# A change to a kernel

A Trainium2 kernel in Tile. Each change is traced through the code before it is run; then its result is given, and at the end why.

## The inputs

From the reference program:

~~~python
D_MODEL = 2048
BATCH = 1
SEQ = 256
DEPTH = 2
N_MIXERS = 2
N_A = (DEPTH + 1) // 2
N_B = DEPTH // 2
CHUNK = 128
A_WIDTH = D_MODEL
A_GROUPS = 16
A_GROUP_DIM = A_WIDTH // A_GROUPS
B_HEADS = 16
B_HEAD_DIM = D_MODEL // B_HEADS
Q_BLOCK = 128
FFN_HIDDEN = ((-(-8 * D_MODEL // 3) + 255) // 256) * 256
N_MOD = 6
EPS = 1e-6
kernel_name = "hybrid_sgu_fox_adaln_trunk"
_drawn_inputs = setup_inputs
def setup_inputs(seed: int = 0) -> dict:
    key = jax.random.key(seed)
    ks = jax.random.split(key, 24)
    D, F_H, AW = D_MODEL, FFN_HIDDEN, A_WIDTH
    nrm = lambda k, shape, s: jax.random.normal(k, shape, jnp.float32) * s
    x = nrm(ks[0], (BATCH, SEQ, D), 1.0)
    c = nrm(ks[1], (BATCH, D), 1.0)
    ada_w = nrm(ks[2], (DEPTH, D, N_MOD * D), 0.5 * D ** -0.5)
    ada_b = nrm(ks[3], (DEPTH, N_MOD * D), 0.02)
    norm_mix_g = 1.0 + nrm(ks[4], (DEPTH, D), 0.02)
    norm_ffn_g = 1.0 + nrm(ks[5], (DEPTH, D), 0.02)
    a_w_in = nrm(ks[6], (N_A, D, 2 * AW), D ** -0.5)
    a_b_in = nrm(ks[7], (N_A, 2 * AW), 0.02)
    a_ln_g = 1.0 + nrm(ks[8], (N_A, AW), 0.02)
    a_ln_b = nrm(ks[9], (N_A, AW), 0.02)
    a_w_s = nrm(ks[10], (N_A, A_GROUPS, CHUNK, CHUNK), CHUNK ** -0.5)
    a_b_s = 1.0 + nrm(ks[11], (N_A, A_GROUPS, CHUNK), 0.02)
    a_w_out = nrm(ks[12], (N_A, AW, D), AW ** -0.5)
    b_w_qkv = nrm(ks[13], (N_B, D, 3 * D), D ** -0.5)
    b_w_f = nrm(ks[14], (N_B, D, B_HEADS), 0.5 * D ** -0.5)
    b_w_in = jnp.concatenate([b_w_qkv, b_w_f], axis=-1)
    b_b_f = jax.random.uniform(ks[15], (N_B, B_HEADS), jnp.float32, 1.0, 6.0)
    b_w_out = nrm(ks[16], (N_B, D, D), D ** -0.5)
    ffn_w_gate = nrm(ks[17], (DEPTH, D, F_H), D ** -0.5)
    ffn_w_up = nrm(ks[18], (DEPTH, D, F_H), D ** -0.5)
    ffn_w_down = nrm(ks[19], (DEPTH, F_H, D), F_H ** -0.5)
    final_g = 1.0 + nrm(ks[20], (D,), 0.02)
    return {"x": x, "c": c, "ada_w": ada_w, "ada_b": ada_b,
            "norm_mix_g": norm_mix_g, "norm_ffn_g": norm_ffn_g,
            "a_w_in": a_w_in, "a_b_in": a_b_in, "a_ln_g": a_ln_g, "a_ln_b": a_ln_b,
            "a_w_s": a_w_s, "a_b_s": a_b_s, "a_w_out": a_w_out,
            "b_w_in": b_w_in, "b_b_f": b_b_f, "b_w_out": b_w_out,
            "ffn_w_gate": ffn_w_gate, "ffn_w_up": ffn_w_up, "ffn_w_down": ffn_w_down,
            "final_g": final_g}
def setup_inputs(seed=0):
    import zlib
    import numpy as np
    out = dict(_drawn_inputs(seed))
    spreads = {}
    factors = {'norm_mix_g': 8.0,
     'norm_ffn_g': 6.686,
     'a_b_in': 8.0,
     'a_ln_g': 8.0,
     'a_ln_b': 8.0,
     'a_b_s': 8.0,
     'final_g': 2.874}
    for name, (base, spread) in spreads.items():
        noise = np.random.default_rng([zlib.crc32(name.encode()), seed]).standard_normal(out[name].shape)
        drawn = base * np.exp(spread * noise) if base else spread * noise
        out[name] = __import__('jax').numpy.asarray(drawn.astype(out[name].dtype))
    for name, factor in factors.items():
        out[name] = (out[name] * factor).astype(out[name].dtype)
    return out
~~~

## The kernel

This version passes the check below.

~~~python
from contextlib import ExitStack
import concourse.bass as bass
import concourse.tile as tile
from concourse import mybir
from concourse._compat import with_exitstack
from concourse.masks import make_identity
F32 = mybir.dt.float32
F32R = mybir.dt.float32r
AF = mybir.ActivationFunctionType
ALU = mybir.AluOpType
AX = mybir.AxisListType
PSUM = bass.MemoryType.PSUM
DRAM = bass.MemoryType.DRAM
P = 128
D = 2048
T = 256
KT = D // P
FH = 5632
FG = FH // 512
NB = T // P
HEADS = 16
EPS = 1e-6
NEG = -3.0e38
SCALE = 1.0 / float(128.0**0.5)
SH1, SC1, G1, SH2, SC2, G2 = range(6)
@with_exitstack
def trunk_kernel(
    ctx: ExitStack,
    tc: tile.TileContext,
    x,
    c,
    ada_w,
    ada_b,
    norm_mix_g,
    norm_ffn_g,
    a_w_in,
    a_b_in,
    a_ln_g,
    a_ln_b,
    a_w_s,
    a_b_s,
    a_w_out,
    b_w_in,
    b_b_f,
    b_w_out,
    ffn_w_gate,
    ffn_w_up,
    ffn_w_down,
    final_g,
    out,
):
    nc = tc.nc
    const = ctx.enter_context(tc.tile_pool(name="const", bufs=1))
    hpool = ctx.enter_context(tc.tile_pool(name="hpool", bufs=4))
    mgp = ctx.enter_context(tc.tile_pool(name="mgp", bufs=4))
    rawp = ctx.enter_context(tc.tile_pool(name="rawp", bufs=5))
    hlp = ctx.enter_context(tc.tile_pool(name="hlp", bufs=4))
    accp = ctx.enter_context(tc.tile_pool(name="accp", bufs=2))
    tmp = ctx.enter_context(tc.tile_pool(name="tmp", bufs=1))
    small = ctx.enter_context(tc.tile_pool(name="small", bufs=4))
    psm = ctx.enter_context(tc.tile_pool(name="psm", bufs=6, space=PSUM))
    psx = ctx.enter_context(tc.tile_pool(name="psx", bufs=2, space=PSUM))
    dram = ctx.enter_context(tc.tile_pool(name="dram", bufs=1, space=DRAM))
    def misc():
        return psx.tile([P, 512], F32, tag="misc", name="misc")
    rows = mgp.tile([P, 16, P], F32, tag="mg", name="rows")
    rows_a, rows_b, rows_c = rows[:96, 0, :], [rows[:96, 1 + i, :] for i in range(2)], rows[:32, 3, :]
    c_row = rows[:16, 4, :]
    def rows_of(v):
        return v.rearrange("o (b p) -> (o b) p", p=P)
    ident = const.tile([P, P], F32, name="ident")
    make_identity(nc, ident)
    nc.sync.dma_start(out=c_row, in_=rows_of(c))
    xt = [mgp.tile([P, D], F32, tag="mg", name="xt") for _ in range(NB)]
    for t in range(NB):
        nc.sync.dma_start(out=xt[t], in_=x[0, P * t : P * t + P, :])
    for r0, n, v in (
        (0, 32, norm_mix_g),
        (32, 32, norm_ffn_g),
        (64, 16, a_b_in[:, 0:D]),
        (80, 16, final_g.rearrange("(o d) -> o d", o=1)),
    ):
        nc.gpsimd.dma_start(out=rows_a[r0 : r0 + n, :], in_=rows_of(v))
    for i in range(2):
        nc.gpsimd.dma_start(out=rows_b[i], in_=rows_of(ada_b[i : i + 1]))
    for i, v in enumerate((a_ln_g, a_ln_b)):
        nc.gpsimd.dma_start(out=rows_c[16 * i : 16 * i + 16, :], in_=rows_of(v))
    bf_col = const.tile([HEADS, 1], F32, name="bf_col")
    nc.gpsimd.dma_start(out=bf_col, in_=b_b_f.rearrange("o h -> h o"))
    fold = const.tile([P, P], F32, name="fold")
    nc.vector.tensor_reduce(
        out=fold[:, :32], in_=ident.rearrange("p (a j) -> p j a", a=4), axis=AX.X, op=ALU.add
    )
    for a in range(1, 4):
        nc.vector.tensor_copy(out=fold[:, 32 * a : 32 * a + 32], in_=fold[:, :32])
    ones = const.tile([P, P], F32, name="ones")
    nc.vector.memset(ones, 1.0)
    eps_col = const.tile([P, 1], F32, name="eps_col")
    nc.vector.memset(eps_col, EPS)
    cact = const.tile([P, KT], F32, name="cact")
    nc.scalar.activation(out=cact[:, 0:1], in_=eps_col, func=AF.Silu)
    pt = misc()
    nc.tensor.transpose(out=pt[:, :16], in_=c_row, identity=ident[:16, :16])
    nc.scalar.activation(out=cact, in_=pt[:, :16], func=AF.Silu)
    cols = const.tile([P, 96], F32, name="cols")
    cols = const.tile([P, 96], F32, name="cols")
    ln_cols = const.tile([P, 32], F32, name="ln_cols")
    lng_col, lnb_col = ln_cols[:, 0:16], ln_cols[:, 16:32]
    gain_mix = [cols[:, 16 * i : 16 + 16 * i] for i in range(2)]
    gain_ffn = [cols[:, 32 + 16 * i : 48 + 16 * i] for i in range(2)]
    bu_col = cols[:, 64:80]
    fg_col = cols[:, 80:96]
    mod = [const.tile([P, 96], F32, name=f"mod{i}") for i in range(2)]
    acol = [[const.tile([P, KT], F32, name=f"acol{i}_{j}") for j in range(2)] for i in range(2)]
    def table(dst, src):
        n = src.shape[0]
        pt = banks(1)[0]
        nc.tensor.transpose(out=pt[:, :n], in_=src, identity=ident[:n, :n])
        nc.vector.tensor_copy(out=dst, in_=pt[:, :n])
    ada_v = [ada_w[i].rearrange("(kt p) (v n) -> p kt v n", p=P, n=D) for i in range(2)]
    ada_acc = {}
    in_bank = [True]
    lo_last, paced = [], []
    summing = []
    places = []
    def ada_chunk(layer, v, b0, q):
        raw = places.pop(0) if places else rawp.tile([P, 4, 512], F32, tag="raw", name="raw")
        nc.sync.dma_start(
            out=raw, in_=ada_v[layer][:, 4 * q : 4 * q + 4, v, P * b0 : P * b0 + 512]
        )
        if q == 0:
            ada_acc[0] = (
                misc() if in_bank[0] else accp.tile([P, 512], F32, tag="acc", name="acc"),
                in_bank[0],
            )
        acc, banked = ada_acc[0]
        for k in range(4):
            kt = 4 * q + k
            if (layer, v, b0) in on_pe:
                with ExitStack() as order:
                    if behind:
                        order.enter_context(tc.issue_after(behind[-1].ins))
                    nc.tensor.matmul(
                        acc[32 * k : 32 * k + 32, :], lhsT=cact32[:, kt, :], rhs=raw[:, k, :],
                        start=(q == 0), stop=(q == 3), skip_group_check=True,
                    )
                continue
            with ExitStack() as order:
                if paced:
                    order.enter_context(tc.issue_after(lo_last[-2].ins))
                if kt == 0:
                    nc.vector.tensor_scalar(
                        out=acc, in0=raw[:, k, :], scalar1=cact[:, 0:1], scalar2=None,
                        op0=ALU.mult,
                    )
                else:
                    nc.vector.scalar_tensor_tensor(
                        out=acc, in0=raw[:, k, :], scalar=cact[:, kt : kt + 1], in1=acc,
                        op0=ALU.mult, op1=ALU.add,
                    )
        if q == 3:
            ada_sum(layer, v, b0, acc, banked)
    def ada_sum(layer, v, b0, acc, banked):
        red = small.tile([P, 4], F32, tag="red", bufs=2, name="red")
        if (layer, v, b0) in on_pe:
            kept = accp.tile([P, 512], F32, tag="acc", name="kept")
            summing[:] = [nc.scalar.copy(out=kept, in_=acc)]
            pt = misc()
            for b in range(4):
                nc.tensor.matmul(
                    pt[:, b : b + 1], lhsT=kept[:, P * b : P * b + P], rhs=ones[:, 0:1],
                    start=True, stop=True,
                )
            nc.vector.tensor_add(
                out=mod[layer][:, 16 * v + b0 : 16 * v + b0 + 4],
                in0=pt[:, 0:4], in1=mod[layer][:, 16 * v + b0 : 16 * v + b0 + 4],
            )
            return ada_col(layer, v, b0)
        if banked:
            kept = accp.tile([P, 512], F32, tag="acc", name="kept")
            nc.scalar.copy(out=kept, in_=acc)
            acc = kept
        pt = misc()
        for b in range(4):
            bs = slice(P * b, P * b + P)
            nc.tensor.transpose(out=pt[:, bs], in_=acc[:, bs], identity=ident)
        for b in range(4):
            junk = tmp.tile([P, T], F32, tag="t", bufs=5, name="junk")
            nc.scalar.activation(
                out=junk[:, :P], in_=pt[:, P * b : P * b + P], func=AF.Identity,
                accum_out=red[:, b : b + 1],
            )
        dst = mod[layer][:, 16 * v + b0 : 16 * v + b0 + 4]
        nc.vector.tensor_add(out=dst, in0=dst, in1=red)
        ada_col(layer, v, b0)
    def ada_col(layer, v, b0):
        dst = mod[layer][:, 16 * v + b0 : 16 * v + b0 + 4]
        half, what = divmod(v, 3)
        if what == 1:
            s = slice(b0, b0 + 4)
            nc.vector.scalar_tensor_tensor(
                out=acol[layer][half][:, s], in0=dst, scalar=1.0,
                in1=(gain_mix, gain_ffn)[half][layer][:, s], op0=ALU.add, op1=ALU.mult,
            )
        ready.add((layer, v, b0))
    on_pe = {(0, v, b) for v in (SH1, SC1) for b in range(0, KT, 4)}
    cact32 = const.tile([P, KT, 32], F32, name="cact32")
    nc.vector.memset(cact32, 0.0)
    nc.vector.tensor_copy(out=cact32[:, :, 0:1], in_=cact.rearrange("p (k o) -> p k o", o=1))
    ready = set()
    ada_todo = [
        (layer, v, b0, q)
        for layer in range(2) for half in range(2)
        for v, b0 in [(3 * half + w, b) for b in range(0, KT, 4) for w in range(2)]
        + [(3 * half + 2, b) for b in range(0, KT, 4)]
        for q in range(4)
    ]
    pump_at = [0.0]
    def ada_next():
        if ada_todo:
            ada_chunk(*ada_todo.pop(0))
    def pump(n):
        pump_at[0] += n
        while pump_at[0] >= 1.0:
            pump_at[0] -= 1.0
            ada_next()
    behind = []
    def whole_sets():
        while ada_todo and ada_todo[0][3]:
            ada_next()
    def between(last, rest):
        if not ada_todo:
            return
        if not rest:
            on_pe.add(ada_todo[0][:3])
        behind[:] = [last]
        for _ in range(3 if rest else 1):
            ada_next()
        behind.clear()
    def need(layer, v, b0):
        while (layer, v, b0) not in ready:
            ada_next()
    n_split = [0, 2]
    def split(out_hi, out_lo, src, eng=None):
        nc.scalar.copy(out=out_hi, in_=src)
        n_split[0] += 1
        if eng is None:
            eng = nc.gpsimd if n_split[0] % n_split[1] == 0 else nc.vector
        ins = eng.tensor_sub(out=out_lo, in0=src, in1=out_hi.bitcast(F32))
        if eng is nc.vector:
            lo_last.append(ins)
    hold = []
    def wchunk(view, k0, nk, c0):
        raw = rawp.tile([P, 4, 512], F32, tag="raw", name="raw")
        nc.sync.dma_start(out=raw[:, :nk, :], in_=view[:, k0 : k0 + nk, c0 : c0 + 512])
        parts = []
        for a in range(0, nk, 2):
            n = min(2, nk - a)
            hi = hlp.tile([P, 2, 512], F32R, tag="hi", name="hi")
            lo = hlp.tile([P, 2, 512], F32R, tag="lo", name="lo")
            with ExitStack() as order:
                behind, eng = hold.pop(0) if hold else ((), None)
                for ins in behind:
                    order.enter_context(tc.issue_after(ins.ins))
                split(hi[:, :n, :], lo[:, :n, :], raw[:, a : a + n, :], eng)
            parts.append((k0 + a, n, hi, lo))
        return parts
    last_mm, ada_first = [], [True]
    def mm_a(ps, parts, xs, first, last, fused=True, order="p"):
        steps = [(k0 + k, hi[:, k, :], lo[:, k, :]) for k0, n, hi, lo in parts for k in range(n)]
        if order == "p":
            runs = [(j, steps[a : a + 2]) for a in range(0, len(steps), 2) for j in range(4)]
        elif order == "k":
            runs = [(j, [st]) for st in steps for j in range(4)]
        else:
            runs = [(j, steps) for j in range(4)]
        for j, some in runs:
            js = slice(P * j, P * j + P)
            for kt, hi, lo in some:
                x, o, start = xs(kt), ps[j][:, 0:T], kt == first
                if fused:
                    nc.tensor.matmul(ps[j], lhsT=hi[:, js], rhs=x, start=start, stop=False)
                else:
                    nc.tensor.matmul(o, lhsT=hi[:, js], rhs=x[:, 0:T], start=start, stop=False)
                    nc.tensor.matmul(o, lhsT=hi[:, js], rhs=x[:, T:], start=False, stop=False)
                last_mm[:] = [
                    nc.tensor.matmul(
                        o, lhsT=lo[:, js], rhs=x[:, 0:T], start=False, stop=(kt == last)
                    )
                ]
    def mm_b(ps, parts, xs, first, last, fused=True, order="p"):
        for k0, n, hi, lo in parts:
            for t in range(NB):
                for k in range(n):
                    kt = k0 + k
                    xh = xs(kt)[:, P * t : P * t + P]
                    xl = xs(kt)[:, T + P * t : T + P * t + P]
                    nc.tensor.matmul(ps[t], lhsT=xh, rhs=hi[:, k, :], start=(kt == first), stop=False)
                    nc.tensor.matmul(ps[t], lhsT=xh, rhs=lo[:, k, :], start=False, stop=False)
                    last_mm[:] = [
                        nc.tensor.matmul(
                            ps[t], lhsT=xl, rhs=hi[:, k, :], start=False, stop=(kt == last)
                        )
                    ]
    def banks(n):
        return [psm.tile([P, 512], F32, tag="mm", name="mm") for _ in range(n)]
    def proj(
        mm, nbank, view, c0, xs, k0=0, k1=KT, rate=0.0, fused=True, head=False, tail=False,
        prep=None, also=None,
    ):
        ps = banks(nbank)
        for k in range(k0, k1, 4):
            if prep and k > k0:
                prep(k)
            parts = wchunk(view, k, min(4, k1 - k), c0)
            order = "k" if head and k == k0 else "j" if tail and k + 4 >= k1 else "p"
            mm(ps, parts, xs, k0, k1 - 1, fused, order)
            if not tail:
                behind[:] = last_mm if ada_first else []
                pump(rate)
                behind.clear()
                ada_first.clear()
            if also:
                also((k - k0) // 4)
        return ps
    def summed(ps):
        s = tmp.tile([P, T], F32, tag="t", bufs=5, name="us")
        nc.scalar.copy(out=s, in_=ps[:, T:])
        nc.vector.tensor_add(out=s, in0=ps[:, 0:T], in1=s)
        return s
    xT = const.tile([P, KT, T], F32, name="xT")
    ssq = const.tile([P, T], F32, name="ssq")
    rstd = const.tile([P, T], F32, name="rstd")
    def add_square(kt):
        if kt == 0:
            return ssq, nc.scalar.activation(out=ssq, in_=xT[:, kt, :], func=AF.Square)
        sq = tmp.tile([P, T], F32, tag="t", bufs=5, name="sq")
        ins = nc.scalar.activation(out=sq, in_=xT[:, kt, :], func=AF.Square)
        if kt < KT - 1:
            nc.gpsimd.tensor_add(out=ssq, in0=ssq, in1=sq)
        return sq, ins
    def rsqrt(y, ms, n, width):
        parts = y.shape[0]
        h = tmp.tile([P, T], F32, tag="t", bufs=5, name="nwt0")[:parts, :width]
        t = tmp.tile([P, T], F32, tag="t", bufs=5, name="nwt1")[:parts, :width]
        first = nc.scalar.activation(
            out=y, in_=ms, func=AF.Abs_reciprocal_sqrt, bias=eps_col[:parts], scale=1.0 / n
        )
        nc.vector.tensor_scalar(
            out=h, in0=ms, scalar1=-0.5 / n, scalar2=-0.5 * EPS, op0=ALU.mult, op1=ALU.add
        )
        nc.vector.tensor_mul(out=t, in0=y, in1=y)
        nc.vector.tensor_mul(out=t, in0=t, in1=h)
        last = nc.vector.scalar_tensor_tensor(
            out=y, in0=t, scalar=1.5, in1=y, op0=ALU.add, op1=ALU.mult
        )
        return first, last
    def load_table(func, after):
        nc.scalar.activation(out=rstd[:, 0:1], in_=after, func=func)
    def norm(sq, stt, square):
        between(last_mm[0], False)
        pn = misc()
        nc.tensor.matmul(pn[:, :T], lhsT=ones, rhs=ssq, start=True, stop=False)
        done = nc.tensor.matmul(pn[:, :T], lhsT=ones, rhs=sq, start=False, stop=True)
        between(done, True)
        table, newton = rsqrt(rstd, pn[:, :T], D, T)
        return [((stt, square), nc.vector), ((newton, table), nc.vector)]
    def head_start(first, prep):
        made = prep(0)
        hold[:] = first + [(made, nc.vector), (made, nc.vector)]
    def split_into(dst, src):
        nc.scalar.copy(out=dst[:, 0:T], in_=src)
        nc.vector.tensor_sub(out=dst[:, T:], in0=src, in1=dst[:, 0:T].bitcast(F32))
    scaled = []
    def modulate(h, k0, n, a, sh):
        ys = {}
        with tc.manual_schedule(engines={nc.vector.engine}):
            for kt in range(k0, k0 + n + 1):
                if kt < k0 + n:
                    y = ys[kt] = tmp.tile([P, T], F32, tag="t", bufs=5, name="xr")
                    ins = nc.vector.scalar_tensor_tensor(
                        out=y, in0=xT[:, kt, :], scalar=a[:, kt : kt + 1], in1=rstd,
                        op0=ALU.mult, op1=ALU.mult,
                    )
                    if kt == k0:
                        scaled[:] = [ins]
                    hi = nc.scalar.activation(
                        out=h(kt)[:, 0:T], in_=y, func=AF.Identity, bias=sh[:, kt : kt + 1]
                    )
                if kt > k0:
                    p = kt - 1
                    lo = nc.vector.scalar_tensor_tensor(
                        out=h(p)[:, T:], in0=ys[p], scalar=sh[:, p : p + 1],
                        in1=h(p)[:, 0:T].bitcast(F32), op0=ALU.add, op1=ALU.subtract,
                    )
        return hi, lo
    def prepare(layer, half, h):
        def prep(k):
            n = 4
            need(layer, 3 * half + 1, k)
            return modulate(h, k, n, acol[layer][half], vec(layer, SH1 + 3 * half))
        return prep
    def vec(layer, v):
        return mod[layer][:, 16 * v : 16 * v + 16]
    def residual(ps, c0, gate, stats, fused=True):
        for j in range(4):
            kt = c0 // P + j
            for half in (ps[j][:, 0:T], ps[j][:, T:])[: 1 + fused]:
                stt = nc.vector.scalar_tensor_tensor(
                    out=xT[:, kt, :], in0=half, scalar=gate[:, kt : kt + 1], in1=xT[:, kt, :],
                    op0=ALU.mult, op1=ALU.add,
                )
            sq, square = add_square(kt) if stats else (None, None)
        return sq, stt, square
    def new_half(name, dtype=F32R):
        return hpool.tile([P, 8, 2 * T], dtype, tag="h", name=name)
    def new_h(name):
        halves = [new_half(name) for _ in range(2)]
        return lambda kt: halves[kt // 8][:, kt % 8, :]
    x_ss = const.tile([P, NB], F32, name="x_ss")
    x_rs = const.tile([P, NB], F32, name="x_rs")
    early = new_half("early", F32)
    places += [early[:, 0:4, :], early[:, 4:8, :]]
    u = [mgp.tile([P, 8, T], F32, tag="mg", name="u")]
    junk = u[0].rearrange("p a b -> p (a b)")
    for t in range(NB):
        nc.scalar.activation(
            out=junk, in_=xt[t], func=AF.Square, accum_out=x_ss[:, t : t + 1]
        )
    rsqrt(x_rs, x_ss, D, NB)
    def x_columns(k0, k1):
        for k in range(k0, k1, 2):
            pt = banks(1)[0]
            for b in range(2):
                for t in range(NB):
                    nc.tensor.transpose(
                        out=pt[:, T * b + P * t : T * b + P * t + P],
                        in_=xt[t][:, P * (k + b) : P * (k + b) + P],
                        identity=ident,
                    )
            nc.vector.tensor_copy(
                out=xT[:, k : k + 2, :], in_=pt.rearrange("p (b t) -> p b t", b=2)
            )
    def x_scale():
        pt = banks(1)[0]
        for t in range(NB):
            nc.tensor.matmul(
                pt[:, P * t : P * t + P], lhsT=x_rs[:, t : t + 1].to_broadcast([P, P]),
                rhs=ident, start=True, stop=True,
            )
        nc.vector.tensor_copy(out=rstd, in_=pt[:, :T])
    with tc.manual_schedule(engines={nc.tensor.engine}):
        x_columns(0, 8)
        ada_next()
        x_columns(8, 12)
        ada_next()
        x_columns(12, 16)
        table(cols, rows_a)
        table(ln_cols, rows_c)
        ada_next()
        x_scale()
        for i in range(2):
            table(mod[i], rows_b[i])
        warm = banks(1)[0]
        def busy(n):
            for _ in range(n):
                nc.tensor.matmul(
                    warm, lhsT=ident, rhs=cact32.rearrange("p a b -> p (a b)"), start=True,
                    stop=True,
                )
        for n in (1, 1, 2, 1, 0):
            ada_next()
            busy(n)
        busy(3)
    win_v = a_w_in[0].rearrange("(kt p) n -> p kt n", p=P)
    hA = new_h("hA")
    u.append(mgp.tile([P, 8, T], F32, tag="mg", name="u"))
    v = [mgp.tile([P, D], F32, tag="mg", name="v") for _ in range(NB)]
    vst = [const.tile([P, 4, 6], F32, name=f"vst{t}") for t in range(NB)]
    def uv_rate(k0, last):
        return (1.5, 0.95, 0.95, last)[k0 // 4]
    def v_group(cg, k0, nk):
        ps = proj(mm_b, NB, win_v, D + 512 * cg, hA, k0, k0 + nk, uv_rate(k0, 1.2))
        for t in reversed(range(NB)):
            s = slice(512 * cg, 512 * cg + 512)
            dst = v[t][:, s]
            nc.vector.tensor_add(out=dst, in0=ps[t], in1=v[t if k0 else 0][:, s])
            if k0 + nk == KT:
                nc.scalar.activation(out=dst, in_=dst, func=AF.Gelu)
                nc.vector.bn_stats(out=vst[t][:, cg, :], in_=dst)
    def u_group(cg, k0, nk):
        ps = proj(mm_a, 4, win_v, 512 * cg, hA, k0, k0 + nk, uv_rate(k0, 0.95), fused=False)
        for j in range(4):
            b = 4 * cg + j
            dst = u[b // 8][:, b % 8, :]
            if k0 == 0:
                nc.scalar.activation(
                    out=dst, in_=ps[j][:, 0:T], func=AF.Identity, bias=bu_col[:, b : b + 1]
                )
            else:
                nc.vector.tensor_add(out=dst, in0=ps[j][:, 0:T], in1=dst)
    prep = prepare(0, 0, hA)
    made = prep(0)
    pre = new_half("pre", F32).rearrange("p a b -> p (a b)").rearrange("p (a d) -> p a d", a=2)
    with tc.issue_after(made[0].ins):
        nc.scalar.dma_start(
            out=v[0], in_=a_b_in[0:1, D : 2 * D].rearrange("o n -> (o n)").partition_broadcast(P)
        )
        nc.scalar.dma_start(
            out=pre[:, 1, :],
            in_=a_b_s[0:1].rearrange("o g t -> (o g t)").partition_broadcast(P),
        )
        nc.scalar.dma_start(
            out=pre[:, 0, :].rearrange("t (g s) -> t g s", s=P),
            in_=a_w_s[0].rearrange("g t s -> t g s"),
        )
    hold[:] = [((summing[0], scaled[0]), nc.vector)] + [(made, nc.vector)] * 3
    for k0, nk in ((0, 4), (4, 4), (8, 4), (12, 4)):
        if k0 == 4:
            wst = pre[:, 0, :].rearrange("t (g s) -> t g s", s=P)
            nc.gpsimd.affine_select(
                out=wst, in_=wst, pattern=[[0, 16], [-1, P]], compare_op=ALU.is_ge,
                fill=0.0, base=0, channel_multiplier=1,
            )
            for g0 in range(0, 16, 4):
                pt = misc()
                for g in range(4):
                    nc.tensor.transpose(
                        out=pt[:, P * g : P * g + P], in_=wst[:, g0 + g, :], identity=ident
                    )
                gs = slice(P * g0, P * g0 + 512)
                nc.scalar.copy(out=pre[:, 0, gs], in_=pt)
                pt = misc()
                nc.tensor.matmul(pt, lhsT=ones, rhs=pre[:, 0, gs], start=True, stop=True)
                for g in range(4):
                    ps1 = slice(P * (g0 + g), P * (g0 + g) + P)
                    nc.vector.scalar_tensor_tensor(
                        out=pre[:, 1, ps1], in0=pt[:, P * g : P * g + P],
                        scalar=lnb_col[:, g0 + g : g0 + g + 1], in1=pre[:, 1, ps1],
                        op0=ALU.mult, op1=ALU.add,
                    )
        for cg in range(4):
            v_group(cg, k0, nk)
        if k0 + nk == KT:
            break
        for cg in range(4):
            if cg == 3:
                prep(k0 + nk)
            u_group(cg, k0, nk)
    vmv = const.tile([P, NB, 2], F32, name="vmv")
    vrs = const.tile([P, NB], F32, name="vrs")
    vsh = const.tile([P, NB], F32, name="vsh")
    def v_stats():
        for t in range(NB):
            nc.vector.bn_aggr(out=vmv[:, t, :], in_=vst[t])
        rsqrt(vrs, vmv[:, :, 1], 1.0, NB)
        nc.vector.scalar_tensor_tensor(
            out=vsh, in0=vmv[:, :, 0], scalar=-1.0, in1=vrs, op0=ALU.mult, op1=ALU.mult
        )
    def v_norm(a):
        for t in range(NB):
            s = slice(a, a + 512)
            nc.scalar.activation(
                out=v[t][:, s], in_=v[t][:, s], func=AF.Identity, scale=vrs[:, t : t + 1],
                bias=vsh[:, t : t + 1],
            )
    sv = new_half("sv", F32).rearrange("p a (g t) -> p (a g) t", t=T)
    bs = pre[:, 1, :].rearrange("p (g t) -> p g t", t=P)
    def sgu(g0):
        pt = banks(1)[0]
        for g in range(g0, g0 + 2):
            for t in range(NB):
                o = T * (g - g0) + P * t
                nc.tensor.matmul(
                    pt[:, o : o + P],
                    lhsT=v[t][:, P * g : P * g + P],
                    rhs=pre[:, 0, P * g : P * g + P],
                    start=True,
                    stop=True,
                )
        for g in range(g0, g0 + 2):
            nc.vector.scalar_tensor_tensor(
                out=sv[:, g, :].rearrange("p (n t) -> p n t", n=NB),
                in0=pt[:, T * (g - g0) : T * (g - g0) + T].rearrange("p (n t) -> p n t", n=NB),
                scalar=lng_col[:, g : g + 1],
                in1=bs[:, g : g + 1, :].to_broadcast([P, NB, P]),
                op0=ALU.mult,
                op1=ALU.add,
            )
    def ublock(b):
        return u[b // 8][:, b % 8, :]
    def gate_u(b):
        nc.scalar.activation(out=ublock(b), in_=ublock(b), func=AF.Gelu)
        nc.vector.tensor_mul(out=ublock(b), in0=ublock(b), in1=sv[:, b, :])
    for cg in range(4):
        u_group(cg, 12, 4)
        if cg == 0:
            v_stats()
            for a in range(0, D, 512):
                v_norm(a)
            continue
        g0, g1 = ((0, 4), (4, 8), (8, 16))[cg - 1]
        for g in range(g0, g1, 2):
            sgu(g)
        for b in range(g0, g1):
            gate_u(b)
    yB = new_h("yB")
    for b in range(KT):
        split_into(yB(b), ublock(b))
    def out_proj(view, src, layer, rate):
        for cg in range(4):
            end = cg == 3
            if end:
                need(layer, G1, 12)
                whole_sets()
                load_table(AF.Abs_reciprocal_sqrt, xT[:, 4, 0:1])
            ps = proj(
                mm_a, 4, view, 512 * cg, src, rate=rate, fused=not end, head=cg == 0, tail=end
            )
            need(layer, G1, 12)
            done = residual(ps, 512 * cg, vec(layer, G1), True, not end)
        return norm(*done)
    first = out_proj(a_w_out[0].rearrange("(kt p) n -> p kt n", p=P), yB, 0, 1.0)
    def ffn(layer, h, kgroups, krate, rate, last, first):
        gv, uv, dv = (
            w[layer].rearrange("(kt p) n -> p kt n", p=P)
            for w in (ffn_w_gate, ffn_w_up, ffn_w_down)
        )
        accs = [
            mgp.tile([P, 8, T], F32, tag="mg", name="gu")[:, :, :] for _ in range(min(kgroups, 4))
        ]
        if kgroups > 4:
            more = new_half("gu", F32).rearrange("p a (b t) -> p (a b) t", t=T)
            accs += [more[:, 8 * i : 8 * i + 8, :] for i in range(kgroups - 4)]
        half = new_half("m")
        def place(n):
            if n < 2:
                return half[:, 4 * n : 4 * n + 4, :]
            return mgp.tile([P, 4, 2 * T], F32R, tag="mg", name="m")
        ms = []
        prep = prepare(layer, 1, h)
        head_start(first, prep)
        for kg in range(4 if kgroups else 0):
            for gi in range(kgroups):
                for w, view in enumerate((gv, uv)):
                    if gi == kgroups - 1 and w == 0 and kg < 3:
                        prep(4 * kg + 4)
                    ps = proj(
                        mm_a, 4, view, 512 * gi, h, 4 * kg, 4 * kg + 4, krate,
                        fused=False, head=kg == gi == w == 0,
                    )
                    for j in range(4):
                        dst = accs[gi][:, 4 * w + j, :]
                        if kg == 0:
                            nc.scalar.copy(out=dst, in_=ps[j][:, 0:T])
                        else:
                            nc.vector.tensor_add(out=dst, in0=ps[j][:, 0:T], in1=dst)
                if kg < 3:
                    continue
                ms.append(place(gi))
                for j in range(4):
                    gate = accs[gi][:, j, :]
                    nc.scalar.activation(out=gate, in_=gate, func=AF.Silu)
                    f = tmp.tile([P, T], F32, tag="t", bufs=5, name="mf")
                    nc.gpsimd.tensor_mul(out=f, in0=gate, in1=accs[gi][:, 4 + j, :])
                    split_into(ms[gi][:, j, :], f)
        n_split[1] = 6
        for pi, (g0, g1) in enumerate(((0, KG), (KG, FG))):
            for g in range(g0, g1 if pi or not kgroups else 0):
                if g == g0:
                    ms.clear()
                m = place(g - g0)
                ms.append(m)
                sg = tmp.tile([P, 4, T], F32, tag="sg", name="sg")
                start = g == 0
                ps = proj(
                    mm_a, 4, gv, 512 * g, h, rate=rate, head=start, prep=prep if start else None
                )
                for j in range(4):
                    s = summed(ps[j])
                    nc.scalar.activation(out=sg[:, j, :], in_=s, func=AF.Silu)
                ps = proj(mm_a, 4, uv, 512 * g, h, rate=rate)
                for j in range(4):
                    s = summed(ps[j])
                    f = tmp.tile([P, T], F32, tag="t", bufs=5, name="mf")
                    nc.gpsimd.tensor_mul(out=f, in0=s, in1=sg[:, j, :])
                    split_into(m[:, j, :], f)
            for cg in range(4):
                end = pi == 1 and cg == 3
                if end:
                    need(layer, G2, 12)
                    whole_sets()
                    load_table(AF.Abs_reciprocal_sqrt, xT[:, 4, 0:1])
                ps = proj(
                    mm_a, 4, dv, 512 * cg, lambda kt: ms[kt // 4 - g0][:, kt % 4, :],
                    4 * g0, 4 * g1, rate=rate, fused=not end, tail=end,
                )
                need(layer, G2, 12)
                done = residual(ps, 512 * cg, vec(layer, G2), pi == 1, not end)
                if last and pi == 1:
                    finish(cg, *done)
        return done
    RATE = 0.5
    KG = 6
    paced.append(True)
    hA = new_h("hA")
    first = norm(*ffn(0, hA, KG, 0.78, RATE, False, first))
    bin_v = b_w_in[0].rearrange("(kt p) n -> p kt n", p=P)
    hA = new_h("hA")
    prep = prepare(1, 0, hA)
    head_start(first, prep)
    def forget_weights():
        fsc = mgp.tile([P, 8, T], F32, tag="mg", name="fsc")
        wf = fsc[:, 4, :].rearrange("p (k h) -> p k h", h=HEADS)
        nc.sync.dma_start(out=wf, in_=bin_v[:, :, 3 * D : 3 * D + HEADS])
        wx = mgp.tile([P, KT, P], F32R, tag="mg", name="wx")
        nc.gpsimd.memset(wx.bitcast(F32), 0.0)
        nc.scalar.copy(out=wx[:, :, 0:HEADS], in_=wf)
        nc.vector.tensor_sub(
            out=wx[:, :, 32 : 32 + HEADS], in0=wf, in1=wx[:, :, 0:HEADS].bitcast(F32)
        )
        return fsc, wx
    fsc, wx = forget_weights()
    in_bank[0] = False
    def forget():
        pf = misc()
        for kt in range(KT):
            nc.tensor.matmul(
                pf, lhsT=wx[:, kt, :], rhs=hA(kt), start=(kt == 0), stop=(kt == KT - 1)
            )
        fq = fsc[:64, 5, :]
        nc.scalar.copy(out=fq, in_=pf[:64, T:])
        nc.vector.tensor_add(out=fq, in0=pf[:64, 0:T], in1=fq)
        pf = misc()
        nc.tensor.matmul(pf[:32, 0:T], lhsT=fold[:64, 0:32], rhs=fq, start=True, stop=True)
        H = HEADS
        fz, fe, fs, fp = (fsc[:H, i, :] for i in range(4))
        nc.scalar.activation(out=fz, in_=pf[:H, 0:T], func=AF.Identity, bias=bf_col)
        nc.scalar.activation(out=fe, in_=fz, func=AF.Abs)
        nc.scalar.activation(out=fe, in_=fe, func=AF.Exp, scale=-1.0)
        nc.vector.tensor_scalar_add(out=fs, in0=fe, scalar1=2.0)
        nc.vector.reciprocal(out=fs, in_=fs)
        nc.vector.tensor_mul(out=fs, in0=fs, in1=fe)
        nc.vector.tensor_mul(out=fe, in0=fs, in1=fs)
        nc.vector.tensor_scalar(
            out=fp, in0=fe, scalar1=1.0 / 17, scalar2=1.0 / 15, op0=ALU.mult, op1=ALU.add
        )
        for d in (13, 11, 9, 7, 5, 3, 1):
            nc.vector.tensor_mul(out=fp, in0=fp, in1=fe)
            nc.vector.tensor_scalar_add(out=fp, in0=fp, scalar1=1.0 / d)
        nc.vector.scalar_tensor_tensor(
            out=fp, in0=fp, scalar=2.0, in1=fs, op0=ALU.mult, op1=ALU.mult
        )
        nc.vector.scalar_tensor_tensor(
            out=fz, in0=fz, scalar=0.0, in1=fp, op0=ALU.min, op1=ALU.subtract
        )
        nc.vector.memset(fe, 0.0)
        nc.vector.tensor_tensor_scan(
            out=fs, data0=fz, data1=fe, initial=0.0, op0=ALU.add, op1=ALU.add
        )
        f_dram = dram.tile([H, T], F32, name="f_dram")
        nc.sync.dma_start(out=f_dram, in_=fs)
        fcol = const.tile([P, NB, H], F32, name="fcol")
        pt = misc()
        for t in range(NB):
            nc.tensor.transpose(
                out=pt[:, H * t : H * t + H], in_=fs[:, P * t : P * t + P], identity=ident[:H, :H]
            )
        nc.vector.tensor_copy(
            out=fcol, in_=pt[:, : NB * H].rearrange("p (t h) -> p t h", t=NB)
        )
        return fcol, f_dram
    oB = new_h("oB")
    pair = [None]
    def weights(h, j, qk, fb, fcol):
        s_ps = misc()
        if j % 2 == 0:
            pair[0] = tmp.tile([P, 8, P], F32, tag="sg", name="s")
        s = pair[0][:, 4 * (j % 2) : 4 * (j % 2) + 4, :]
        nc.gpsimd.memset(s[:, 1, :], NEG)
        for t in range(NB):
            w = P * (t + 1)
            nc.tensor.matmul(
                s_ps[:, T * t : T * t + w],
                lhsT=qk[:, j, P * t : P * t + P],
                rhs=qk[:, 4 + j, 0:w],
                start=True,
                stop=True,
            )
        sf = s.rearrange("p a b -> p (a b)")
        for t in range(NB):
            w = P * (t + 1)
            nc.vector.scalar_tensor_tensor(
                out=sf[:, T * t : T * t + w],
                in0=s_ps[:, T * t : T * t + w],
                scalar=fcol[:, t, h : h + 1],
                in1=fb[:, j, 0:w],
                op0=ALU.add,
                op1=ALU.subtract,
            )
        nc.gpsimd.affine_select(
            out=s[:, 0::3, :], in_=s[:, 0::3, :], pattern=[[0, 2], [-1, P]],
            compare_op=ALU.is_ge, fill=NEG, base=0, channel_multiplier=1,
        )
        nm = small.tile([P, NB], F32, tag="nm", name="nm")
        nc.vector.tensor_reduce(
            out=nm, in_=s.rearrange("p (t a) b -> p t (a b)", t=NB), axis=AX.X, op=ALU.max,
            negate=True,
        )
        rs = small.tile([P, NB], F32, tag="rs", name="rs")
        for t in range(NB):
            w = P * (t + 1)
            nc.scalar.activation(
                out=sf[:, T * t : T * t + w], in_=sf[:, T * t : T * t + w], func=AF.Exp,
                bias=nm[:, t : t + 1], accum_out=rs[:, t : t + 1],
            )
        ri = small.tile([P, NB], F32, tag="ri", name="ri")
        nc.vector.reciprocal(out=ri, in_=rs)
        for t in range(NB):
            w = P * (t + 1)
            nc.vector.tensor_scalar_mul(
                out=sf[:, T * t : T * t + w], in0=sf[:, T * t : T * t + w],
                scalar1=ri[:, t : t + 1],
            )
        p_ps = misc()
        for i, b in enumerate((0, 2, 3)):
            nc.tensor.transpose(out=p_ps[:, P * i : P * i + P], in_=s[:, b, :], identity=ident)
        nc.scalar.copy(out=qk[:, j, :], in_=p_ps[:, 0:T])
        nc.scalar.copy(out=qk[:, 4 + j, 0:P], in_=p_ps[:, T : T + P])
    def weighted(h, j, qk, vt):
        o_ps = misc()
        vs = slice(P * j, P * j + P)
        nc.tensor.matmul(
            o_ps[:, 0:T], lhsT=vt[:, 0, vs], rhs=qk[:, j, :], start=True, stop=False
        )
        nc.tensor.matmul(
            o_ps[:, P:T], lhsT=vt[:, 1, vs], rhs=qk[:, 4 + j, 0:P], start=False, stop=True
        )
        split_into(oB(h), o_ps[:, 0:T])
    for g in range(4):
        qk = mgp.tile([P, 8, T], F32, tag="mg", name="qk")
        for w, (off, scale) in enumerate(((0, SCALE), (D, 1.0))):
            start = g == w == 0
            ps = proj(
                mm_a, 4, bin_v, off + 512 * g, hA, rate=RATE, head=start,
                prep=prep if start else None,
            )
            for j in range(4):
                s = tmp.tile([P, T], F32, tag="t", bufs=5, name="us")
                nc.scalar.mul(out=s, in_=ps[j][:, T:], mul=scale)
                nc.vector.scalar_tensor_tensor(
                    out=qk[:, 4 * w + j, :], in0=ps[j][:, 0:T], scalar=scale, in1=s,
                    op0=ALU.mult, op1=ALU.add,
                )
            if start:
                fcol, f_dram = forget()
        vf = mgp.tile([P, 8, T], F32, tag="mg", name="vf")
        vt = vf[:, 0:4, :].rearrange("p (t a) b -> p t (a b)", t=NB)
        fb = vf[:, 4:8, :]
        nc.sync.dma_start(
            out=fb,
            in_=f_dram[4 * g : 4 * g + 4, :].rearrange("h t -> (h t)").partition_broadcast(P),
        )
        ps = proj(
            mm_b, NB, bin_v, 2 * D + 512 * g, hA, rate=RATE,
            also=lambda j: weights(4 * g + j, j, qk, fb, fcol),
        )
        for t in range(NB):
            nc.scalar.copy(out=vt[:, t, :], in_=ps[t])
        for j in range(4):
            weighted(4 * g + j, j, qk, vt)
    in_bank[0] = True
    first = out_proj(b_w_out[0].rearrange("(kt p) n -> p kt n", p=P), oB, 1, RATE)
    hA = new_h("hA")
    fin = {}
    def finish(cg, sq, *_):
        if cg == 0:
            o = new_half("ot", F32).rearrange("p a b -> p (a b)")
            fin["o"] = o.rearrange("p (t d) -> p t d", t=NB)
        if cg == 3:
            pr = misc()
            for t in range(NB):
                ts, rs = slice(P * t, P * t + P), slice(2 * t, 2 * t + 2)
                nc.tensor.matmul(pr[:, rs], lhsT=ssq[:, ts], rhs=ones[:, 0:2], start=True, stop=False)
                nc.tensor.matmul(pr[:, rs], lhsT=sq[:, ts], rhs=ones[:, 0:2], start=False, stop=True)
            fin["r"] = const.tile([P, 2 * NB], F32, name="rcol")
            with tc.manual_schedule(engines={nc.vector.engine}):
                rsqrt(fin["r"], pr[:, : 2 * NB], D, 2 * NB)
                for a in range(0, 1536, 512):
                    scale_rows(a, a + 512)
                rows_back(cg)
            send(1536, D)
        else:
            rows_back(cg)
    def send(a, b):
        for t in range(NB):
            nc.sync.dma_start(out=out[0, P * t : P * t + P, a:b], in_=fin["o"][:, t, a:b])
    def scale_rows(a, b):
        for t in range(NB):
            piece = fin["o"][:, t, a:b]
            nc.vector.tensor_scalar_mul(
                out=piece, in0=piece, scalar1=fin["r"][:, 2 * t : 2 * t + 1]
            )
        send(a, b)
    def rows_back(cg):
        for t in range(NB):
            pt = misc()
            for j in range(4):
                kt = 4 * cg + j
                y = tmp.tile([P, T], F32, tag="t", bufs=5, name="fy")[:, :P]
                nc.vector.tensor_scalar_mul(
                    out=y, in0=xT[:, kt, P * t : P * t + P], scalar1=fg_col[:, kt : kt + 1]
                )
                nc.tensor.transpose(out=pt[:, P * j : P * j + P], in_=y, identity=ident)
            dst = fin["o"][:, t, 512 * cg : 512 * cg + 512]
            if cg < 3:
                nc.scalar.copy(out=dst, in_=pt)
            else:
                nc.scalar.mul(out=dst, in_=pt, mul=fin["r"][:, 2 * t : 2 * t + 1])
    ffn(1, hA, 0, 0.0, RATE, True, first)
    assert not ada_todo
_INS = [
    "x", "c", "ada_w", "ada_b", "norm_mix_g", "norm_ffn_g", "a_w_in", "a_b_in", "a_ln_g",
    "a_ln_b", "a_w_s", "a_b_s", "a_w_out", "b_w_in", "b_b_f", "b_w_out", "ffn_w_gate",
    "ffn_w_up", "ffn_w_down", "final_g",
]
_OUTS = [((1, T, D), "float32")]
def kernel(**inputs):
    import numpy as _np
    import concourse.bacc as _bacc
    import concourse.tile as _tile
    from concourse import mybir as _mybir
    from concourse.bass_utils import run_bass_kernel_spmd as _run
    nc = _bacc.Bacc("TRN2", target_bir_lowering=False, num_devices=1)
    arrays, args = {}, []
    for name in _INS:
        a = _np.ascontiguousarray(inputs[name])
        arrays[f"in_{name}_dram"] = a
        args.append(
            nc.dram_tensor(
                f"in_{name}_dram", a.shape, _mybir.dt.from_np(a.dtype), kind="ExternalInput"
            ).ap()
        )
    for i, (shape, dtype) in enumerate(_OUTS):
        dt = _mybir.dt.from_np(_np.dtype(dtype))
        args.append(nc.dram_tensor(f"out_{i}_dram", shape, dt, kind="ExternalOutput").ap())
    with _tile.TileContext(nc, schedule_with_timeline_sim=True) as tc:
        trunk_kernel(tc, *args)
    r = _run(nc, [arrays], core_ids=[0])
    got = tuple(r.results[0][f"out_{i}_dram"] for i in range(len(_OUTS)))
    return got[0]
~~~

## The check

Each version is built for the chip and then run in the instruction-level simulator with its race detector on. The run must end, and the outputs must be finite and agree with the reference within bounds. A version can fail by a data race, a semaphore race, a deadlock, NaN or inf, wrong values, a read of memory that it has not written, or a refusal by the build. The simulator fills memory that was never written with NaN and refuses most reads of bytes that still belong to an earlier tile. Tile gives a tile its slot at its first write; tiles of one tag take their slots in the order in which the code first writes them, while other ready work may be reordered; a deadlock over slots is found when the kernel is built. The race detector takes semaphore waits and drains, with what follows from them, as order. Queue order serves between TensorE's matmuls and transposes, except in the row-tile case below; on another engine it does not order a compute instruction's write after an earlier compute instruction's read, whatever the distance. It also counts as data races, when nothing orders them, two engines on one PSUM bank and 32-partition quadrant, reads included; two matmuls from different row tiles of one tiling mode into one bank and quadrant; and two Pool instructions in which different Q7 cores both read or both write the same 16 partitions, the cores being counted from each operand's start partition. A wait on an engine's compute instruction covers its earlier compute instructions. Most reads of SBUF or PSUM bytes last written under another tensor's name are refused, padding included.

## Change 1, to the kernel above

~~~diff
--- before.py
+++ after.py
@@ -607,7 +607,7 @@
     yB = new_h("yB")
     for b in range(KT):
         split_into(yB(b), ublock(b))
-    def out_proj(view, src, layer, rate):
+    def out_proj(view, src, layer, rate, also=None):
         for cg in range(4):
             end = cg == 3
             if end:
@@ -615,7 +615,8 @@
                 whole_sets()
                 load_table(AF.Abs_reciprocal_sqrt, xT[:, 4, 0:1])
             ps = proj(
-                mm_a, 4, view, 512 * cg, src, rate=rate, fused=not end, head=cg == 0, tail=end
+                mm_a, 4, view, 512 * cg, src, rate=rate, fused=not end, head=cg == 0, tail=end,
+                also=also,
             )
             need(layer, G1, 12)
             done = residual(ps, 512 * cg, vec(layer, G1), True, not end)
@@ -837,13 +838,17 @@
             o_ps[:, P:T], lhsT=vt[:, 1, vs], rhs=qk[:, 4 + j, 0:P], start=False, stop=True
         )
         split_into(oB(h), o_ps[:, 0:T])
+    late = []
+    def next_head(_, n=1):
+        for _ in range(min(n, len(late))):
+            weighted(*late.pop(0))
     for g in range(4):
         qk = mgp.tile([P, 8, T], F32, tag="mg", name="qk")
         for w, (off, scale) in enumerate(((0, SCALE), (D, 1.0))):
             start = g == w == 0
             ps = proj(
                 mm_a, 4, bin_v, off + 512 * g, hA, rate=RATE, head=start,
-                prep=prep if start else None,
+                prep=prep if start else None, also=next_head,
             )
             for j in range(4):
                 s = tmp.tile([P, T], F32, tag="t", bufs=5, name="us")
@@ -867,10 +872,9 @@
         )
         for t in range(NB):
             nc.scalar.copy(out=vt[:, t, :], in_=ps[t])
-        for j in range(4):
-            weighted(4 * g + j, j, qk, vt)
+        late += [(4 * g + j, j, qk, vt) for j in range(4)]
     in_bank[0] = True
-    first = out_proj(b_w_out[0].rearrange("(kt p) n -> p kt n", p=P), oB, 1, RATE)
+    first = out_proj(b_w_out[0].rearrange("(kt p) n -> p kt n", p=P), oB, 1, RATE, lambda k: next_head(k, 2))
     hA = new_h("hA")
     fin = {}
     def finish(cg, sq, *_):
~~~

### Trace

1. Hunks in order.
 - `out_proj` gains `also=None` and forwards it to `proj`. No buffer changes by itself.
 - `late = []` and `next_head(_, n=1)` are new. They call `weighted` on stored tuples, touching `misc` banks (psx, 2 slots), `oB` (hpool) and old `qk`/`vt` (mgp tag "mg", 4 slots).
 - The q and k projections pass `also=next_head`.
 - The loop `for j in range(4): weighted(...)` after the v projection becomes `late += [...]`.
 - The second `out_proj` call passes `lambda k: next_head(k, 2)`.

2. Python mechanics. `proj` ends each trip with `also((k - k0) // 4)`, so one integer reaches `_`, and the lambda hands over `n=2`. The inner `for _` overwrites only a dummy. `min(n, len(late))` gives 0 on an empty list. The layer-0 call `out_proj(..., yB, 0, 1.0)` keeps `also=None`, and `if also` skips it. The tuple `(4 * g + j, j, qk, vt)` matches `weighted(h, j, qk, vt)` and is built at once, so the later rebinding of `qk` and `vt` does not alter it.

3. Count of the pops. With g=0, `late` is empty during q and k, so eight calls do nothing. After v of g=0 it holds heads 0..3. With g=1, q has chunks k=0,4,8,12, giving four calls that pop heads 0,1,2,3; k finds it empty. g=2 pops 4..7 and g=3 pops 8..11. After g=3 heads 12..15 remain for `out_proj`.

4. Are heads 12..15 written before `out_proj` reads them? In cg=0, chunk 0 reads kt 0..3, then `also(0)` pops heads 12 and 13. Chunk 1 reads kt 4..7, then `also(1)` pops 14 and 15. Chunk 2 reads 8..11, written in g=3. Chunk 3 reads 12..15, all written two chunks earlier in the code. `split_into(oB(h), ...)` fills both 0:T and T: of each row, so hi and lo both exist. Tile sees the writes ahead of the reads and places semaphores. For cg=1..3 the list is empty and every row is complete.

5. Do the mg slots suffice now that `qk` and `vf` live longer? First writes run fsc, wx, qk0, vf0, qk1, vf1, qk2 and so on. The tile call for `qk` comes before the pops, but its first write is the `scalar_tensor_tensor` after the q projection.
 - First trip: fsc, wx, qk0 and vf0 fill four slots. `fsc` and `wx` are last used in `forget()`, inside g=0 (projection, transposes of `fs`, the store to `f_dram`).
 - g=1: qk1 and vf1 take those two slots while qk0 and vf0 are read by the pops.
 - g=2: qk2 needs qk0, whose last reader is the popped `weighted` of head 3 in g=1. That does not wait on qk2. vf2 likewise takes vf0.
 - g=3 repeats this with qk1 and vf1. The FFN `m` tiles come after `out_proj`, when heads 12..15 have been read.
 No cycle appears.

6. Is the old data still intact when read late? `weights` writes probabilities into `qk[:, j, :]` and `qk[:, 4 + j, 0:P]` during the v projection of its own group. The next group's q and k results go to a different `qk` tile, and its `fb` DMA goes to a different `vf`. `vt` is copied by `nc.scalar.copy(out=vt[:, t, :], in_=ps[t])` before the tuple enters the list. The bytes keep their owner because release waits for all accessors, the popped matmuls among them.

7. PSUM banks. `weighted` opens a `misc` bank while a projection holds four "mm" banks of psm. That is a separate pool, so the open accumulation groups keep their has_written bits: the Trainium skill's PSUM page limits a `first_mm` clear to its own 2 KiB bank and quadrants. Inside `o_ps` the first matmul covers 0:256 with start, and the second adds 128:256 without start; nothing else writes that bank between them.

8. Can the two `misc` slots jam in `out_proj`? `in_bank[0] = True` is set before it, so an ada accumulator opened at q=0 by `pump` may hold one slot over several chunks. This is the new combination: earlier `weighted` ran with `in_bank` false. Suppose acc holds slot A. The first `o_ps` takes slot B, is drained by the ScalarE copy and VectorE subtraction of `split_into`, and releases B. The second `o_ps` takes B again, since slots come from a free pool rather than a fixed rotation. The later acc steps need only `raw` and VectorE, and their pacing edge points to an earlier `lo`. `ada_sum` copies acc to `kept`, then takes a `misc` slot that B or A supplies. If a set opened with accp before the switch, `ada_acc[0]` carries its own `banked` flag. The question ends without a jam.

9. TensorE order. In g=1 the popped matmul for head 0 follows q chunk 0 and waits for `vt` of g=0, which ScalarE fills from v banks already stopped, and for head 0's probabilities written in v of g=0. Neither waits on q of g=1. The v projection's two banks plus q's four make six "mm" slots. In `out_proj` the same holds with `vt` of g=3. No wait points forward.

10. Side state. `weighted` changes neither `last_mm` nor `lo_last`, so `between` in `norm` and the `paced` edges refer to the same kinds of instruction as before. `behind` is cleared before `also`. `hold` is consumed in g=0's first chunks, when no pop occurs. The vector-only manual schedule of `modulate` in the attention part also sits in g=0 and encloses no popped head. Pump counts are unchanged, so `assert not ada_todo` sees the same number.

11. hpool. attention hA takes two "h" slots and oB two. oB's first half is now first written in g=1 by head 0, and its second half in g=3 by head 8, still after both hA halves. The next hA is written by `head_start` only after `out_proj`, reusing the attention hA; the order of first writes is unchanged.

12. Operand legality. `split_into` takes `o_ps` on ScalarE and VectorE with a single PSUM input and SBUF outputs; GpSimd gets no PSUM operand. The matmul shapes and dtypes are those of the moved function.

13. Weighing. No fault was met. The riskiest new access is `out_proj`'s chunk 3 reading oB rows 12..15, closed by `next_head(k, 2)` after chunks 0 and 1; next is the shared `misc` pair, closed by the release after each `split_into`. The forecast is that the version passes.

Verdict before the run: it passes the check (chance of passing: 90 in 100).

### Result

The version passed the check. It also gave the right result on a Trainium2 chip.

## Why change 1 passed

A near version read memory that it had not written, or went out of bounds:

~~~text
RuntimeError: Attempt to read data for sbuf tensor oB_11892 (id: 1436) accessed memory that's potentially conflicting with
  - m_3590 (line 416, id: 432)
~~~

From that version to this one:

~~~diff
--- before.py
+++ after.py
@@ -840,6 +840,6 @@
         split_into(oB(h), o_ps[:, 0:T])
     late = []
-    def next_head(_):
-        if late:
+    def next_head(_, n=1):
+        for _ in range(min(n, len(late))):
             weighted(*late.pop(0))
     for g in range(4):
@@ -875,5 +875,5 @@
         late += [(4 * g + j, j, qk, vt) for j in range(4)]
     in_bank[0] = True
-    first = out_proj(b_w_out[0].rearrange("(kt p) n -> p kt n", p=P), oB, 1, RATE, next_head)
+    first = out_proj(b_w_out[0].rearrange("(kt p) n -> p kt n", p=P), oB, 1, RATE, lambda k: next_head(k, 2))
     hA = new_h("hA")
     fin = {}
~~~

The weak point is the end of the attention. After the g loop, `late` still holds heads 12 to 15, and their rows of `oB` are written only by `weighted`, called from inside the `out_proj` that reads them.

In `proj`, each trip calls `mm(...)` first and `also((k - k0) // 4)` last, so a pop serves later chunks only. With `lambda k: next_head(k, 2)`, heads 12 and 13 come after chunk 0 of cg=0 and heads 14 and 15 after chunk 1. Chunk 3, the first to read kt 12 to 15, follows both. Tile then orders those reads after the writes.

The near version popped one head per chunk: 12, 13, 14 after chunks 0, 1, 2. Chunk 3 then read kt 15 before head 15 was written; its pop came after that chunk. Its message names a read of `oB_11892` conflicting with `m_3590`. That is likely row 15 in the second half of `oB`, where an `m` half made by `new_half("m")` had been; the message gives no row.

The deciding rule comes from the check's text: most reads of bytes still belonging to an earlier tile are refused. Tile orders a read after writes already traced; it does not move a later write ahead of it.

Inside the g loop one pop per chunk suffices: four q chunks empty four heads.

The trace in hindsight. The forecast was right. Step 4 decided it: it ran the pops against the chunks and found heads 12 to 15 written before chunk 3.

Two wordings are false. Step 4 says the rows are "all written two chunks earlier": that fits heads 14 and 15 (after chunk 1), but heads 12 and 13 follow chunk 0, three chunks before. Step 10 says the manual schedule of `modulate` "also sits in g=0": `head_start` runs `prep(0)` before the g loop, and only `prep(4)`, `prep(8)` and `prep(12)` fall in g=0. Neither alters the finding, since no popped head lies inside any of them.

The pass settles the slot doubts of steps 5, 8 and 11 for this build. No step rested on left-out lines.

To carry over. When producers are deferred into the loop that consumes their output, count pops per trip against the first trip that reads each row, and note whether the hook runs before or after that trip's reads.
